# A change to a kernel

A Trainium2 kernel in raw Bass. Each change is traced through the code before it is run; then its result is given, and at the end why.

## The inputs

From the reference program:

~~~python
D_MODEL = 1024
BATCH = 1
SEQ = 128
DEPTH = 2
DEC_BATCH = 1
DEC_SEQ = 512
PAST_LEN = 128
GRID_W = 64
ROPE_THETA = 10000.0
Q_BLOCK = 128
EPS = 1e-6
HEAD_DIM = 64
CHUNK = 128
A_GROUPS = 8
A_GROUP_DIM = 64
A_WIDTH = A_GROUPS * A_GROUP_DIM
B_HEADS = 8
B_KV_HEADS = 2
B_GROUP = B_HEADS // B_KV_HEADS
B_WIDTH = B_HEADS * HEAD_DIM
EV_IN = 2 * A_WIDTH + B_WIDTH + 2 * B_KV_HEADS * HEAD_DIM
EV_SPLITS = (A_WIDTH, 2 * A_WIDTH, 2 * A_WIDTH + B_WIDTH, 2 * A_WIDTH + B_WIDTH + B_KV_HEADS * HEAD_DIM)
EV_OUT = A_WIDTH + B_WIDTH
C_HEADS = 8
C_NOPE = 64
C_ROPE = 32
C_V = 64
C_Q_LORA = 256
C_KV_LORA = 128
C_WIDTH = C_HEADS * C_V
D_WIDTH = 512
D_CONV = 3
OD_IN = C_Q_LORA + C_KV_LORA + C_ROPE + 3 * D_WIDTH
OD_SPLITS = (C_Q_LORA, C_Q_LORA + C_KV_LORA, C_Q_LORA + C_KV_LORA + C_ROPE,
             C_Q_LORA + C_KV_LORA + C_ROPE + D_WIDTH, C_Q_LORA + C_KV_LORA + C_ROPE + 2 * D_WIDTH)
OD_OUT = C_WIDTH + D_WIDTH
N_EXPERTS = 16
EXPERT_FF = 512
~~~

The reference program's inputs, by name, type and shape:

~~~text
x_prompt: float32 [1, 128, 1024]
x_sample: float32 [1, 512, 1024]
c: float32 [1, 1024]
cache_attn_k: float32 [1, 1, 2, 128, 64]
cache_attn_v: float32 [1, 1, 2, 128, 64]
cache_mla_ckv: float32 [1, 1, 128, 128]
cache_mla_krope: float32 [1, 1, 128, 32]
c_ctx: float32 [1024]
w_mod: float32 [2, 1024, 6144]
b_mod: float32 [2, 6144]
norm1: float32 [2, 1024]
norm2: float32 [2, 1024]
ev_w_in: float32 [1, 1024, 1792]
ev_q_norm: float32 [1, 64]
ev_k_norm: float32 [1, 64]
ev_w_s: float32 [1, 8, 128, 128]
ev_b_s: float32 [1, 8, 128]
ev_w_out: float32 [1, 1024, 1024]
od_w_in: float32 [1, 1024, 1952]
od_q_a_norm: float32 [1, 256]
od_kv_a_norm: float32 [1, 128]
od_w_uq: float32 [1, 256, 768]
od_w_ukv: float32 [1, 128, 1024]
od_conv_w: float32 [1, 3, 512]
od_w_out: float32 [1, 1024, 1024]
moe_router: float32 [2, 1024, 16]
moe_w_gate: float32 [2, 16, 1024, 512]
moe_w_up: float32 [2, 16, 1024, 512]
moe_w_down: float32 [2, 16, 512, 1024]
final_norm: float32 [1024]
~~~

## The kernel

This version passes the check below. Parts that the changes do not touch are left out, as marked.

~~~python
from contextlib import ExitStack
import numpy as np
import concourse.bass as bass
from concourse import mybir
F32 = mybir.dt.float32
F32R = mybir.dt.float32r
U32 = mybir.dt.uint32
ALU = mybir.AluOpType
ACT = mybir.ActivationFunctionType
AX = mybir.AxisListType
P = 128
D = 1024
KD = D // P
NL, NC = 512, 128
T = NL + NC
HT = T // 2
NT = T // P
LAYERS = 2
# ... lines 19 to 21 left out
EPS = 1e-6
# ... lines 23 to 25 left out
KEYS = P + T
E = 16
CAP_L, CAP_C = 2 * NL // E, 2 * NC // E
CAP = CAP_L + CAP_C
FF = 512
CTX_ROW, RANKED = 32, 32 + E
NH = NL // 2
TILE_AT = (0, 2, 1, 3, 4)
# ... lines 34 to 36 left out
LAT, CTX = slice(0, NL), slice(NL, T)
GROUPS = (LAT, CTX)
# ... lines 39 to 48 left out
LKEYS = P + NL
PAIRS = HEADS // 2
# ... lines 51 to 65 left out
MOD_AT = {"start": [2, 3, 0, 1], "qk": [4, 5], "first scores": [6, 7], (0, "out"): [8, 9, 10], (0, "rank"): [11, 12],
# ... lines 67 to 77 left out
class PsumPlan:
# ... lines 79 to 82 left out
    def add(self, name, banks, reader, in_order=True):
        assert name not in self.full, name
        self.order.append(name)
        self.full[name] = len(self.order)
        self.reader[name], self.banks[name] = reader, banks
        if in_order:
            self.frees(name)
    def frees(self, name):
        self.count[self.reader[name]] += 1
        self.freed[name] = self.count[self.reader[name]]
# ... lines 93 to 98 left out
    def before(self, name):
        at, found = self.full[name] - 1, []
# ... lines 101 to 107 left out
def plan_psum():
# ... lines 109 to 122 left out
    scale, shift = MOD_AT["start"][:2], MOD_AT["start"][2:]
# ... lines 124 to 128 left out
    for L in range(LAYERS):
# ... lines 130 to 186 left out
        for n in range(len(STEPS) + LAG[L] + 1):
            if n < len(STEPS):
                p.add((L, "S", n), [0, 1, 2, 3], "act")
            if L == 0 and 1 <= n <= len(MOD_AT["first scores"]):
                p.add(("mod turned", MOD_AT["first scores"][n - 1]), [2 * n + 3], "dve")
            if L == 0 and n < len(MOD_AT["first scores"]):
                p.add(("mod rows", MOD_AT["first scores"][n]), [2 * n + 4], "act")
# ... lines 194 to 200 left out
        for m in range(KD):
            p.add((L, "out", m), [2 * (m % 3), 2 * (m % 3) + 1], "dve")
            if m // 2 < len(under):
                p.add(("mod turned" if m % 2 else "mod rows", under[m // 2]), [6 + m % 2], "dve" if m % 2 else "act")
            if m == 0:
                p.add((L, "shift turned"), [7], "act")
            if m == 4:
# ... lines 208 to 220 stand in the diff
        p.add(("mod turned", ranked[0]), [4], "dve", in_order=False)
        p.add(("mod rows", ranked[1]), [7], "act")
        p.add(("mod turned", ranked[1]), [5], "dve", in_order=False)
        if L == LAYERS - 1:
            for t in range(NT):
                p.add(("x out", t), [(6, 0, 2)[t % 3], (7, 1, 3)[t % 3]], "act")
        p.add((L, "gates ctx"), [2], "act")
        p.add((L, "gates"), [1], "dve"), p.add((L, "mirrored"), [3], "dve")
        for c in ranked:
            p.frees(("mod turned", c))
# ... lines 231 to 236 left out
        for b in range(2):
            one((L, "moe", f"ctx{b}"), "dve")
# ... lines 239 to 246 left out
    def piece(key, src, split, used, place=None):
# ... lines 248 to 255 left out
    after = {"va": lambda m: ("va", m, 2), "kv": lambda m: "v", "ckv": lambda m: "kr", "cq": lambda m: ("cq", 1)}
    def chunk(c, places=(None, None)):
        Lc, j = divmod(c, MODS)
        for half in range(2):
# ... lines 260 to 266 left out
    for L in range(LAYERS):
# ... lines 268 to 272 left out
        for kind, at in IN[L]:
# ... lines 274 to 312 left out
def first(e):
    return e if isinstance(e, int) else e[1]
def piece_number(e, what, add=0):
# ... lines 316 to 320 left out
def trunk(nc, a, out):
    plan = plan_psum()
    stream, piece, split_piece = plan_weights(a)
    with ExitStack() as ctx:
        def sb(name, n, dt=F32, rows=P):
            return ctx.enter_context(nc.sbuf_tensor(name, [rows, n], dt))
        def sem(name):
            return ctx.enter_context(nc.semaphore(name))
        xT_ = sb("xT", KD * T)
        stage = sb("stage", SLOTS * PIECE)
# ... lines 331 to 337 stand in the diff
        bcol = sb("bcol", 96)
        sT_ = sb("sT", 2 * KD)
        sP_ = sb("sP", 32 * KD)
        mod_ = sb("mod", LAYERS * 48 * 2)
        amul_ = sb("amul", LAYERS * 2 * 2 * KD)
        mrow = sb("mrow", MODC)
        stat = sb("stat", 16)
        small = sb("small", 320)
        bs = small[0:8, P:2 * P]
        arena = sb("arena", 13568)
        psum = ctx.enter_context(nc.psum_tensor("psum", [P, 8, 512], F32))
# ... lines 349 to 356 left out
        ident, ones_d, blk64 = cst[:, C_ID:C_ID + P], cst[:, C_ONED:C_ONED + P], cst[:, C_BLK:C_BLK + P]
# ... lines 358 to 369 left out
        sq = [arena[:, T * s:T * s + T] for s in range(2)]
# ... lines 371 to 374 left out
        router = router_[:, :].rearrange("p (l k e) -> p l k e", l=LAYERS, k=KD)
        rstd = arena[:, 1280:1920]
        var = sq[1]
# ... lines 378 to 424 left out
        h_sum = [arena[:, at:at + T] for at in [9248 + T * k for k in range(6)] + [6144, 2048]]
        htok = [arena[:, at:at + D] for at in (0, 1024, 4096, 5120, 2688)]
        xs = [t[0:CAP, 1024 + D * s:1024 + D * s + D].bitcast(F32) for t in (h_hi_, h_lo_) for s in range(2)]
        ysb = [arena[0:CAP, 4096 + D * s:4096 + D * s + D] for s in range(2)]
        work, work_both, work_ctx = (arena[rows, 7584:7584 + NH] for rows in (slice(0, 2 * E), slice(0, RANKED), slice(CTX_ROW, RANKED)))
        mirror, lists = arena[0:CAP_L, 7872:7872 + CAP_L], arena[0:CAP_L, 7936:7936 + 4 * E]
        first_wins, index_step = arena[0:CAP_L, 8000:8000 + E], arena[0:CAP_L, 8016:8016 + E]
        sig, hid = arena[0:CAP, 8224:8224 + FF], arena[0:CAP, 8736:8736 + FF]
        aff, aff_e = v3(arena, 8224, NT, E), v3(arena, 8304, NT, E)
# ... lines 434 to 439 stand in the diff
        rowmax, rowsum = arena[:, 9024:9029], arena[:, 9029:9034]
        vals = arena[0:RANKED, 7168:7168 + CAP_L]
        idx = arena[0:RANKED, 7248:7248 + CAP_L].bitcast(U32)
        idxf = arena[0:RANKED, 7328:7328 + CAP_L]
        gates = arena[0:CAP, 7408:7408 + E]
        slots = arena[0:CAP, 7424:7424 + E].bitcast(U32)
        x_hi, x_lo = v3(h_hi_, 0, KD, CAP), v3(h_lo_, 0, KD, CAP)
# ... lines 447 to 455 left out
        xtok = v3(arena, 7552, NT, D)
# ... lines 457 to 462 left out
        gate_turned = small[0:2 * KD, 0:P]
        consts_in, rows_in, x_in, router_in, sel_in, zeroed, zero_out = (
            sem(n) for n in ("consts_in", "rows_in", "x_in", "router_in", "sel_in", "zeroed", "zero_out"))
        psum_full = sem("psum_full")
        freed = {"act": sem("freed_act"), "dve": sem("freed_dve")}
        stage_in = [sem(f"stage_in{s}") for s in range(PLACES)]
# ... lines 469 to 475 stand in the diff
        sq_ready, sq_used, sq_added, h_scaled, h_hi_ready, h_lo_ready = (
            sem(n) for n in ("sq_ready", "sq_used", "sq_added", "h_scaled", "h_hi_ready", "h_lo_ready"))
        proj_norm, head_root_ready = sem("proj_norm"), sem("head_root_ready")
        roped = sem("roped")
        k_swapped, perm_ready = sem("k_swapped"), sem("perm_ready")
        cat_hi, cat_lo = sem("cat_hi"), sem("cat_lo")
        o_hi = sem("o_hi")
        new_out = sem("new_out")
        s_max, s_norm = sem("s_max"), sem("s_norm")
        aff_exp, aff_done, topk_done = (sem(n) for n in ("aff_exp", "aff_done", "topk_done"))
        h_out = [sem(f"h_out{s}") for s in range(NT)]
        mirror_zeroed, mirror_ready = sem("mirror_zeroed"), sem("mirror_ready")
        ranked_ctx, modulated = sem("ranked_ctx"), sem("modulated")
        gate_turned_out, gate_rows_in, gain_rows_in, x_stored = (
            sem(n) for n in ("gate_turned_out", "gate_rows_in", "gain_rows_in", "x_stored"))
        acc_out_in = [sem(f"acc_out_in{t}") for t in range(NT)]
        x_added, x_squared, mean_ready, y_done, y_out = (sem(n) for n in ("x_added", "x_squared", "mean_ready", "y_done", "y_out"))
        gathered = [sem(f"gathered{s}") for s in range(AHEAD)]
        rows_full, rows_hi, rows_lo, silu_done, hid_ready, hidT_full, hidT_hi, hidT_lo, y_ready = (
            sem(n) for n in ("rows_full", "rows_hi", "rows_lo", "silu_done", "hid_ready", "hidT_full", "hidT_hi", "hidT_lo", "y_ready"))
        hid_step = sem("hid_step")
        scattered, acc_in = sem("scattered"), [sem(f"acc_in{b}") for b in range(2)]
        dve_step, squares_joined = sem("dve_step"), sem("squares_joined")
        token_numbers, one_hot_ready, last_added = (sem(n) for n in ("token_numbers", "one_hot_ready", "last_added"))
        def filled(eng, name):
            eng.wait_ge(psum_full, plan.full[name])
        def emptied(eng, name):
            eng.wait_ge(freed[plan.reader[name]], plan.freed[name])
        def bank(name, i=0):
            return psum[:, plan.banks[name][i], :]
        def pair(name, rows=P, n=T):
            b = plan.banks[name][0]
            return psum[0:rows, b:b + 2, :].rearrange("p b n -> p (b n)")[:, 0:n]
# ... lines 509 to 511 left out
        def halves(name, rows=P):
            b = plan.banks[name][0]
            return psum[0:rows, b:b + 2, 0:HT]
        def two(t):
            return t.rearrange("p (b n) -> p b n", b=2)
# ... lines 517 to 555 left out
        def _(sp):
# ... lines 557 to 569 left out
            for L in range(LAYERS):
# ... lines 571 to 582 left out
                def expert_piece(e, what):
                    m, half = piece_number(e, what), int(what[1])
# ... lines 585 to 589 left out
                    if m < SLOTS + len(lent_places):
# ... lines 591 to 594 left out
                        else:
                            filled(sp, (L, "h", NT - 1))
                            if n in OUT_PLACES and L == LAYERS - 1:
                                sp.wait_ge(x_stored, 16 * NT)
# ... lines 599 to 610 left out
                for t in range(NT):
                    sp.wait_ge(rows_shifted, NT * L + t + 1)
# ... lines 613 to 631 left out
            sp.wait_ge(y_out, 16 * NT)
        @block.gpsimd
        def _(pool):
            def add_squares(L, which):
                for k in range(1, KD - 1):
                    pool.wait_ge(sq_ready, SQUARES[L, which] + k + 1)
                    if k >= 2:
                        pool.wait_ge(sq_added, (KD - 2) * ADDED[L, which] + k - 1)
                    nc.gpsimd.tensor_tensor(rstd, rstd, sq[k % 2], ALU.add).then_inc(sq_added, 1)
# ... lines 641 to 647 left out
            pool.wait_ge(router_zeroed, 1)
# ... lines 649 to 657 left out
            def clear(L):
                pool.dma_start(acc_dram[L].rearrange("(p t) (b n) -> p (t b) n", p=P, b=2),
                               zeros.rearrange("p (o n) -> p o n", o=1).to_broadcast([P, 2 * NT, D // 2])).then_inc(zero_out, 16)
            for L in range(LAYERS):
# ... lines 662 to 719 left out
                def scatter(e):
                    pool.wait_ge(y_ready, E * L + e + 1)
                    if e == 0 and L == LAYERS - 1:
                        pool.wait_ge(x_stored, 16 * NT)
# ... lines 724 to 748 left out
        def _(pe):
            squared, added = [0], [0]
            def begin(name):
                for other in plan.before(name):
                    emptied(pe, other)
            def mm(o, w, x, first, last):
                return pe.matmul(o, w, x, start=first, stop=last, skip_group_check=True)
            def norm_sum(name, weights, k, tiles=KD, at=0):
                squared[0] += 1
                pe.wait_ge(sq_ready, squared[0])
                mm(bank(name, 0), weights, sq[(at + k) % 2][:, LAT], k == 0, k == tiles - 1)
                ins = mm(bank(name, 1)[:, 0:NC], weights, sq[(at + k) % 2][:, CTX], k == 0, k == tiles - 1)
                ins.then_inc(sq_used if k < tiles - 1 else psum_full, 1)
# ... lines 762 to 765 left out
            def norm_sum_of_two(name):
# ... lines 767 to 772 left out
                pe.wait_ge(sq_ready, squared[0])
                mm(bank(name, 0), ones_d, sq[(KD - 1) % 2][:, LAT], False, True)
                mm(bank(name, 1)[:, 0:NC], ones_d, sq[(KD - 1) % 2][:, CTX], False, True).then_inc(psum_full, 1)
            def head_sums(name):
                begin(name)
                for m in range(5):
                    squared[0] += 1
                    pe.wait_ge(sq_ready, squared[0])
# ... lines 781 to 804 left out
            def mod_rows(c):
                begin(("mod rows", c))
                for half in range(2):
# ... lines 808 to 812 left out
                    ins.then_inc(psum_full if half else mod_used, 1)
# ... lines 814 to 829 left out
            def weights(key):
# ... lines 831 to 835 left out
            def project(key, names, at=(0, P), h0=None, tiles=tuple(range(KD)), halfway=None):
                hi, lo = weights(key)
                for name, c in zip(names, at):
                    begin(name)
                    for k in tiles:
# ... lines 841 to 845 left out
                        for half in range(2):
                            tk = slice(HT * half, HT * half + HT)
                            ins = passes(bank(name, half)[:, 0:HT], w, (h_hi[:, k, tk], h_lo[:, k, tk]), k == tiles[0], k == tiles[-1])
                    ins.then_inc(psum_full, 1)
            def project_by_rows(key, names, h0):
# ... lines 851 to 853 left out
                for k in range(KD):
                    h_tile(h0 + k + 1)
                    for name, c in zip(names, (0, P)):
                        for half in range(2):
                            tk = slice(HT * half, HT * half + HT)
# ... lines 859 to 864 left out
            pe.transpose(bank("cols")[:, 0:R_END], small[0:R_END, 0:P], ident[0:R_END, 0:R_END]).then_inc(psum_full, 1)
            pe.transpose(bank("bias cols")[:, 0:96], small[0:96, P:2 * P], ident[0:96, 0:96]).then_inc(psum_full, 1)
# ... lines 867 to 869 left out
            scale, shift = MOD_AT["start"][:2], MOD_AT["start"][2:]
# ... lines 871 to 879 left out
            for L in range(LAYERS):
                if L > 0:
                    name = (L, "norm", 0)
                    begin(name)
                    for k in range(JOINED + 1):
                        if k < JOINED:
                            pe.wait_ge(sq_ready, squared[0] + k + 1)
# ... lines 887 to 896 left out
                if L == 0:
                    def project_va(j):
# ... lines 899 to 901 left out
                        for k in range(KD):
                            for b, tiles in enumerate(((0, 1), (2, 3), (4,))):
                                for n, t in enumerate(tiles):
                                    tk = slice(P * t, P * t + P)
# ... lines 906 to 931 left out
                    pe.transpose(bank("cache k")[:, 0:P], small[:, 0:P], ident).then_inc(psum_full, 1)
# ... lines 933 to 936 left out
                    for m in QK_ORDER:
# ... lines 938 to 940 left out
                        mm(bank(name, 1)[:, 0:NC], pick_rows[:, P * m:P * m + P], head_root[:, CTX], True, True).then_inc(psum_full, 1)
# ... lines 942 to 968 left out
                    pe.transpose(bank("new k")[:, 0:P], kT[:, P + NL:KEYS], ident).then_inc(psum_full, 1)
# ... lines 970 to 974 left out
                else:
# ... lines 976 to 980 left out
                    pe.transpose(bank("cache ckv")[:, 0:P], small[:, 0:KVL], ident).then_inc(psum_full, 1)
# ... lines 982 to 993 left out
                    mm(bank("kr rot"), perm_odd, kr[:, P:P + NL], True, True).then_inc(psum_full, 1)
# ... lines 995 to 1018 left out
                    for r in range(2):
                        emptied(pe, ("qr", r))
                        begin(("qr rot", r))
                        mm(bank(("qr rot", r)), perm_odd, qr[:, r, LAT], True, True).then_inc(psum_full, 1)
                    begin("new ckv")
                    pe.transpose(bank("new ckv")[:, 0:P], ckv[:, P + NL:KEYS], ident).then_inc(psum_full, 1)
                    begin("new kr")
                    pe.transpose(bank("new kr")[:, 0:ROPE], kr[0:ROPE, P + NL:KEYS], ident[0:ROPE, 0:ROPE]).then_inc(psum_full, 1)
# ... lines 1027 to 1035 left out
                def scores(i):
# ... lines 1037 to 1039 left out
                    if STEPS[i] is None:
                        parts = [(512 * (j % 2) + P * (j // 2), j, CTX, slice(LKEYS, KEYS)) for j in range(PAIRS)]
                    else:
                        j, t = STEPS[i]
                        tk = slice(P * t, P * t + P)
                        parts = [(0, j, tk, slice(0, 512)), (512, j, tk, slice(512, LKEYS))]
# ... lines 1046 to 1074 left out
                def values(i):
# ... lines 1076 to 1078 left out
                    for n, (half, _) in enumerate(source_of(i)):
                        if n % 4 == 0:
                            emptied(pe, (L, "T", i, n // 4))
                        moving = pT[L][i % 2][:, P * n:P * n + P]
# ... lines 1083 to 1112 left out
                for m in range(KD):
# ... lines 1114 to 1119 left out
                    if m == 0:
                        name = (L, "shift turned")
                        begin(name)
                        pe.transpose(bank(name)[0:2 * KD, 0:P], mod_blocks_of(L, 3), ident).then_inc(psum_full, 1)
                    if m == 4:
                        name = (L, "shift logits")
                        begin(name)
                        pe.wait_ge(router_in, 32)
                        for k in range(KD):
                            g = 32 * (k % 4)
                            ins = mm(bank(name)[g:g + 32, 0:2], router[:, L, k, :], mod[:, L, 3, k, :], k < 4, k >= 4)
                        ins.then_inc(psum_full, 1)
                    if m == 6:
                        name = (L, "shift spread")
                        emptied(pe, (L, "shift logits"))
                        begin(name)
                        pe.wait_ge(fold_ready, 1)
# ... lines 1137 to 1180 stand in the diff
                for n in range(2):
                    both_halves = aff[:, 2 * n:2 * n + 2, :].rearrange("p t e -> p (t e)")
                    ins = pe.transpose(bank((L, "aff"))[0:2 * E, P * n:P * n + P], both_halves, ident)
# ... lines 1184 to 1189 stand in the diff
                turn_mod(ranked[0])
                mod_rows(ranked[1])
                turn_mod(ranked[1])
                if L == LAYERS - 1:
                    for t in range(NT):
                        begin(("x out", t))
                        for k in range(KD):
                            ins = pe.transpose(pair(("x out", t), n=D)[:, P * k:P * k + P], xT[:, k, P * t:P * t + P], ident)
                        ins.then_inc(psum_full, 1)
                pe.wait_ge(ranked_ctx, L + 1)
                begin((L, "gates ctx"))
                both = ident[CTX_ROW:RANKED, CTX_ROW:RANKED]
                mm(bank((L, "gates ctx"))[CAP_L:CAP, 0:E], vals[CTX_ROW:RANKED, 0:CAP_C], both, True, True)
                mm(bank((L, "gates ctx"))[CAP_L:CAP, E:2 * E], idxf[CTX_ROW:RANKED, 0:CAP_C], both, True, True).then_inc(psum_full, 1)
                pe.wait_ge(topk_done, L + 1)
                begin((L, "gates"))
                pe.transpose(bank((L, "gates"))[0:CAP_L, 0:2 * E], vals[0:2 * E, :], ident[0:2 * E, 0:2 * E])
                pe.transpose(bank((L, "gates"))[0:CAP_L, 2 * E:4 * E], idxf[0:2 * E, :], ident[0:2 * E, 0:2 * E]).then_inc(psum_full, 1)
# ... lines 1208 to 1212 left out
                if L == LAYERS - 1:
                    pe.wait_ge(modulated, 1)
                    begin("gate rows")
                    pe.transpose(bank("gate rows")[0:2 * KD, 0:P], mod_blocks_of(L, 5), ident).then_inc(psum_full, 1)
# ... lines 1217 to 1230 left out
                def rows_times(e, what, b):
                    hi, lo = expert_weights(e, what)
                    half = int(what[1])
# ... lines 1234 to 1318 left out
        def _(act):
            squares_used, logs = [0], [0]
            def freeing(ins):
                ins.then_inc(freed["act"], 1)
            def evacuate(name, dst, src, **kw):
                filled(act, name)
                freeing(nc.scalar.activation(dst, src, ACT.Copy, **kw))
            def split(key):
                pc = piece[key]
                act.wait_ge(stage_in[pc["place"]], arrived(pc["p"]))
                if pc["q"] >= SPLITS:
                    used(act, split_piece[pc["q"] - SPLITS])
                if key == ("ckv", 0):
                    (hi, src), (hi4, src4) = spread_key(w_hi, pc)
                    nc.scalar.activation(hi, src, ACT.Copy)
                    nc.scalar.activation(hi4, src4, ACT.Copy).then_inc(hi_ready, 1)
                    return
                nc.scalar.activation(split_slot(w_hi, pc["q"], pc["n"]), slot(pc), ACT.Copy).then_inc(hi_ready, 1)
            def squares_for_pool(L, which, before):
                under = MOD_AT[(L, "out")] if which == 1 else ()
                for k in range(KD):
                    if k == 0 and before is not None:
                        filled(act, before)
                    if k >= 3:
                        act.wait_ge(sq_added, (KD - 2) * ADDED[L, which] + k - 2)
                    emptied(act, x_last(L, which, k))
                    nc.scalar.activation(rstd if k == 0 else sq[k % 2], xT[:, k, :], ACT.Square).then_inc(sq_ready, 1)
                    if (L, which) == (0, 0) and k in (4, 6):
# ... lines 1347 to 1352 stand in the diff
                                 bank(name)[0:2 * KD, 0:P].rearrange("r (a b) -> r b a", b=8))
                        emptied(act, name)
                        for g in range(2):
                            act.dma_start(shift_dram[L, g].rearrange("(b k a) -> k b a", b=8, k=KD),
                                          shift_turned[g:2 * KD:2, :].rearrange("k (b a) -> k b a", b=8)).then_inc(shift_out, 16)
# ... lines 1358 to 1370 stand in the diff
                    for g, grp in enumerate(GROUPS):
                        ins = nc.scalar.activation(h_hi[:, k, grp], hf[k % 2][:, grp], ACT.Identity,
                                                   bias=mod[:, L, 0, k, g:g + 1])
                    ins.then_inc(h_hi_ready, 1)
                    if L == 0 and k == 1:
                        modulation("start", slice(3, None))
                    if L > 0 and k == 3:
                        modulation("next norm", slice(1, 2))
            def modulation(at, part=slice(None)):
                for c in MOD_AT[at][part]:
                    if mod_before(c) is not None:
                        filled(act, ("mod turned", mod_before(c)))
                    evacuate(("mod rows", c), mrow[:, :], bank(("mod rows", c)))
# ... lines 1384 to 1393 left out
            for r, n in ((R_EVQ, "ev_q_norm"), (R_EVK, "ev_k_norm")):
                for half in range(2):
                    act.dma_start(small[r:r + 1, HD * half:HD * half + HD], a[n]).then_inc(rows_in, 16)
            act.dma_start(small[0:96, P:2 * P], a["b_mod"].rearrange("l (k p) -> (l k) p", p=P)).then_inc(rows_in, 16)
            act.preload_act_table_set("natural_log_exp_and_others")
            evacuate("cols", cols[:, 0:R_END], bank("cols")[:, 0:R_END])
            evacuate("bias cols", bcol[:, :], bank("bias cols")[:, 0:96])
            emptied(act, "bias cols")
            for g, r in enumerate((R_C, R_CTX)):
# ... lines 1403 to 1414 stand in the diff
                        emptied(act, x_last(L, 0, k))
# ... lines 1416 to 1422 stand in the diff
                    split(key)
                if L == 0:
                    def evacuate_q(m):
                        evacuate(("q", m), two(qT[:, m, :]), halves(("q", m)))
                    def evacuate_va(j):
                        for b, (t0, n) in enumerate(((0, 2), (2, 2), (4, 1))):
                            evacuate(("va", j, b), va[:, t0:t0 + n, 256 * j:256 * j + 256],
# ... lines 1430 to 1432 left out
                    evacuate("wsT0", arena[:, 12672:12672 + 4 * P], bank("wsT0"))
                    filled(act, "wsT1")
                    nc.scalar.activation(arena[:, 12672 + 4 * P:12672 + 7 * P], bank("wsT1")[:, 0:3 * P], ACT.Copy)
                    freeing(nc.scalar.activation(wsT7, bank("wsT1")[:, 3 * P:4 * P], ACT.Copy))
                    evacuate("pick rows", pick_rows, pair("pick rows", 10, 5 * P), scale=float(HD))
# ... lines 1438 to 1441 left out
                    evacuate("k", two(kT[:, P:KEYS]), halves("k"))
                    evacuate("v", two(vT), halves("v"))
# ... lines 1444 to 1455 left out
                    nc.scalar.activation(head_root, head_var, ACT.Ln).then_inc(log_done, 1)
                    logs[0] += 1
                    act.wait_ge(log_done, logs[0])
                    nc.scalar.activation(head_root, head_root, ACT.Exp, scale=-0.5).then_inc(root_done, 1)
# ... lines 1460 to 1470 left out
                else:
# ... lines 1472 to 1477 left out
                    nc.scalar.activation(sq[0], cq[:, 0, :], ACT.Square).then_inc(sq_ready, 1)
                    nc.scalar.activation(sq[1], cq[:, 1, :], ACT.Square).then_inc(sq_ready, 1)
# ... lines 1480 to 1486 left out
                    nc.scalar.activation(sq[0], ckv[:, P:KEYS], ACT.Square).then_inc(sq_ready, 1)
                    squares_used[0] += 1
                    for name, squared, root in (("cq norm", sq[1], rstd), ("ckv norm", sq[0], rstd_kv)):
                        emptied(act, name)
                        nc.scalar.activation(root, squared, ACT.Ln).then_inc(log_done, 1)
                        logs[0] += 1
                    for n, root in enumerate((rstd, rstd_kv)):
                        act.wait_ge(log_done, logs[0] - 1 + n)
                        nc.scalar.activation(root, root, ACT.Exp, scale=-0.5).then_inc(root_done, 1)
# ... lines 1496 to 1540 left out
                def turned(i):
# ... lines 1542 to 1545 left out
                def head_out(i):
# ... lines 1547 to 1551 left out
                    if STEPS[i] is None:
                        dst, src = h_hi[:, kk:kk + PAIRS, CTX], bank(name).rearrange("p (j n) -> p j n", j=PAIRS)
                    else:
                        dst, src = h_hi[:, kk + STEPS[i][0], LAT], bank(name)
                    nc.scalar.activation(dst, src, ACT.Copy).then_inc(o_hi, 1)
                for n in range(len(STEPS) + LAG[L] + 2):
                    if n - LAG[L] - 2 >= 0:
                        head_out(n - LAG[L] - 2)
                    if n < len(STEPS):
                        exponent(n)
                    if L == 0 and n < len(MOD_AT["first scores"]):
                        modulation("first scores", slice(n, n + 1))
                    if 0 <= n - LAG[L] < len(STEPS):
# ... lines 1565 to 1574 stand in the diff
                def rows_scaled(t):
                    at = TILE_AT[t]
                    evacuate((L, "h", t), htok[t].rearrange("t (k q) -> t k q", k=KD),
                             pair((L, "h", t), n=D).rearrange("t (q k) -> t k q", k=KD), scale=token_root[:, at:at + 1])
                rows_scaled(0)
                evacuate((L, "aff"), work, bank((L, "aff"))[0:2 * E, 0:NH])
                evacuate((L, "aff ctx"), work_ctx[:, 0:NC], bank((L, "aff ctx"))[CTX_ROW:RANKED, 0:NC])
# ... lines 1582 to 1584 left out
                modulation((L, "rank"), slice(0, 1))
                rows_scaled(4)
                modulation((L, "rank"), slice(1, 2))
                if L == LAYERS - 1:
                    for t in range(NT):
                        evacuate(("x out", t), x_out[t], pair(("x out", t), n=D))
# ... lines 1591 to 1594 left out
                filled(act, (L, "gates ctx"))
# ... lines 1596 to 1620 left out
                def gate_silu(e):
                    act.wait_ge(moe_used, piece_number(e, "u1", 6 * n0 + 1))
                    nc.scalar.activation(sig, psum[0:CAP, 4 + first(e) % 2, :], ACT.Silu).then_inc(silu_done, 1)
# ... lines 1624 to 1667 left out
            def root_out_of(n):
                t = TAIL_ORDER[n]
                act.wait_ge(mean_ready, n + 1)
                nc.scalar.activation(root_out[:, t:t + 1], squares_out[:, t:t + 1], ACT.Ln).then_inc(log_done, 1)
                logs[0] += 1
                act.wait_ge(log_done, logs[0])
                nc.scalar.activation(root_out[:, t:t + 1], root_out[:, t:t + 1], ACT.Exp, scale=-0.5).then_inc(root_done, 1)
# ... lines 1675 to 1686 left out
        def _(dve):
            step_count, roots = [0], [0]
            def then(ins):
                step_count[0] += 1
                ins.then_inc(dve_step, 1)
                dve.wait_ge(dve_step, step_count[0])
            def freeing(ins):
                ins.then_inc(freed["dve"], 1)
            def rest(dst, src, hi):
                return nc.vector.tensor_tensor(dst, src, hi.bitcast(F32), ALU.subtract)
            def split(key):
                pc = piece[key]
                dve.wait_ge(hi_ready, pc["q"] + 1)
                if key == ("ckv", 0):
                    for (hi, src), (lo, _) in zip(spread_key(w_hi, pc), spread_key(w_lo, pc)):
                        ins = rest(lo, src, hi)
                    ins.then_inc(lo_ready, 1)
                    return
                rest(split_slot(w_lo, pc["q"], pc["n"]), slot(pc), split_slot(w_hi, pc["q"], pc["n"])).then_inc(lo_ready, 1)
# ... lines 1706 to 1709 left out
            def root_of(name, width=D):
                filled(dve, name)
                freeing(nc.vector.tensor_scalar(var, pair(name), D / width, EPS, ALU.mult, ALU.add))
                split(in_keys(name[0])[0])
                roots[0] += 1
                dve.wait_ge(root_done, roots[0])
                newton(var, rstd)
            def norm(L):
# ... lines 1718 to 1752 left out
            def turned_mod(c):
# ... lines 1754 to 1767 left out
                if j in (3, 9):
                    which, r = (0, R_N1) if j == 3 else (1, R_N2)
# ... lines 1770 to 1772 left out
                    then(ins)
            def modulation(at, part=slice(None)):
                for c in MOD_AT[at][part]:
                    turned_mod(c)
            then(nc.vector.memset(sP_[:, :], 0.0))
            nc.vector.memset(router_[:, :], 0.0).then_inc(router_zeroed, 1)
            dve.wait_ge(consts_in, 16)
            then(nc.vector.memset(pick_, 0.0))
# ... lines 1781 to 1784 left out
            then(nc.vector.tensor_scalar(sT_[:, :], sT_[:, :], 1.0, None, ALU.add))
            then(nc.vector.reciprocal(sT_[:, :], sT_[:, :]))
            for g, r in enumerate((R_C, R_CTX)):
                ins = nc.vector.tensor_tensor(sP[:, :, g], sT[:, :, g], cols[:, r:r + KD], ALU.mult)
            ins.then_inc(silu_ready, 1)
            for b in range(2):
                filled(dve, ("x", f"ctx{b}"))
                freeing(nc.vector.tensor_copy(xT[:, 4 * b:4 * b + 4, CTX], bank(("x", f"ctx{b}")).rearrange("p (k n) -> p k n", k=4)))
# ... lines 1793 to 1798 stand in the diff
                if g < 3:
                    then(ins)
            ins.then_inc(fold_ready, 1)
            modulation("start", slice(0, 2))
            root_of((0, "norm", 0))
            modulation("start", slice(2, 3))
            for L in range(LAYERS):
                keys = in_keys(L)
                norm(L)
                split(keys[1])
                if L > 0:
                    modulation("next norm")
                split(keys[2])
                if L == 0:
                    for key in keys[3:6]:
                        split(key)
                    filled(dve, "qk norm")
                    freeing(nc.vector.tensor_scalar(head_var, pair("qk norm", 10), EPS, None, ALU.add))
                    roots[0] += 1
                    dve.wait_ge(root_done, roots[0])
# ... lines 1819 to 1859 left out
                else:
# ... lines 1861 to 1870 left out
                    dve.wait_ge(root_done, roots[0])
# ... lines 1872 to 1877 left out
                    dve.wait_ge(root_done, roots[0])
# ... lines 1879 to 1985 left out
                for m in range(KD):
                    name = (L, "out", m)
                    filled(dve, name)
                    for src, tk, g in group_halves(name):
                        ins = nc.vector.scalar_tensor_tensor(xT[:, m, tk], src, mod[:, L, 2, m, g:g + 1], xT[:, m, tk], ALU.mult, ALU.add)
                    freeing(ins)
                    if m == 1:
                        split((L, "out", 3))
                    if m % 2 and m // 2 < len(MOD_AT[(L, "out")]):
                        modulation((L, "out"), slice(m // 2, m // 2 + 1))
                    if m == 6:
                        name = (L, "shift spread")
# ... lines 1998 to 2000 left out
                        freeing(nc.vector.tensor_copy(shift_part[:, 4:5, :], both[:, 1]))
                    if L == 0 and m == 5:
                        dve.wait_ge(zero_out, 16)
                    if m >= 3:
                        emptied(dve, (L, "out", m))
                    for k in (range(4) if m == 3 else (m,) if m > 3 else ()):
                        for g, grp in enumerate(GROUPS):
# ... lines 2008 to 2028 stand in the diff
                dve.wait_ge(aff_exp, L + 1)
                then(nc.vector.tensor_reduce(rowsum, aff_e[:, :, :], AX.X, ALU.add))
                then(nc.vector.reciprocal(rowsum, rowsum))
                nc.vector.tensor_tensor(aff[:, :, :], aff_e[:, :, :], rowsum.rearrange("p (t o) -> p t o", o=1).to_broadcast([P, NT, E]), ALU.mult)\
                    .then_inc(aff_done, 1)
                emptied(dve, (L, "aff ctx"))
                for r in range(CAP_L // 8):
                    rows, from_ = (slice(0, RANKED), work_both) if r < CAP_C // 8 else (slice(0, 2 * E), work)
                    c8 = slice(8 * r, 8 * r + 8)
                    then(nc.vector.max(vals[rows, c8], from_))
                    then(nc.vector.max_index(idx[rows, c8], vals[rows, c8], from_))
# ... lines 2040 to 2049 stand in the diff
                high, high_idx, low, low_idx = lists[:, 0:E], lists[:, 2 * E:3 * E], mirrored[:, E:2 * E], mirrored[:, 3 * E:4 * E]
                filled(dve, (L, "mirrored"))
                if L == 0:
                    dve.wait_ge(new_out, 32)
                nc.vector.tensor_tensor(first_wins, high, low, ALU.is_ge)
                then(nc.vector.scalar_tensor_tensor(index_step, high_idx, -float(NH), low_idx, ALU.add, ALU.subtract))
                then(nc.vector.tensor_tensor(index_step, index_step, first_wins, ALU.mult))
                nc.vector.tensor_tensor(gates[0:CAP_L, :], high, low, ALU.max)
                freeing(nc.vector.scalar_tensor_tensor(slots[0:CAP_L, :], index_step, float(NH), low_idx, ALU.add, ALU.add))
# ... lines 2059 to 2138 left out
            def mean_of(n):
                t = TAIL_ORDER[n]
                mean = squares_out[:, t:t + 1]
                dve.wait_ge(x_squared, n + 1)
                nc.vector.tensor_scalar(mean, mean, 1.0 / D, EPS, ALU.mult, ALU.add).then_inc(mean_ready, 1)
            def scale_rows(n):
                t = TAIL_ORDER[n]
                mean, root = squares_out[:, t:t + 1], root_out[:, t:t + 1]
                roots[0] += 1
                dve.wait_ge(root_done, roots[0])
# ... lines 2149 to 2153 left out
                nc.vector.scalar_tensor_tensor(dst, summed_rows(t), root, gain, ALU.mult, ALU.mult).then_inc(y_done, 1)
# ... lines 2155 to 2207 left out
~~~

## The check

Each version is built for the chip and then run in the instruction-level simulator with its race detector on. The run must end, and the outputs must be finite and agree with the reference within bounds. A version can fail by a data race, a semaphore race, a deadlock, NaN or inf, wrong values, a read of memory that it has not written, or a refusal by the build. The simulator fills memory that was never written with NaN and refuses most reads of bytes that still belong to an earlier tile.

## Change 1, to the kernel above

~~~diff
--- before.py
+++ after.py
@@ -208,13 +208,13 @@
                 p.add((L, "shift logits"), [7], "act")
             if m == 6:
                 p.add((L, "shift spread"), [6], "dve")
-        p.add((L, "logits"), [4, 5], "act")
-        p.add((L, "norm", 1), [6], "dve")
-        p.add((L, "logits turned"), [7], "dve")
-        for t in range(3):
+        p.add((L, "logits"), [4], "act"), p.add((L, "logits ctx"), [5], "dve")
+        p.add((L, "logits turned"), [6, 7], "dve")
+        for t in range(2):
             p.add((L, "h", t), [2 * t, 2 * t + 1], "act", in_order=False)
         p.add((L, "aff"), [6], "act", in_order=False), p.add((L, "aff ctx"), [7], "act", in_order=False)
-        p.frees((L, "h", 0)), p.frees((L, "aff")), p.frees((L, "aff ctx")), p.frees((L, "h", 1)), p.frees((L, "h", 2))
+        p.frees((L, "h", 0)), p.frees((L, "aff")), p.frees((L, "aff ctx")), p.frees((L, "h", 1))
+        p.add((L, "h", 2), [4, 5], "act")
         p.add((L, "h", 3), [0, 1], "act")
         p.add(("mod rows", ranked[0]), [6], "act")
         p.add((L, "h", 4), [2, 3], "act")
@@ -331,7 +331,7 @@
         w_hi, w_lo = sb("w_hi", SPLITS * PIECE, F32R), sb("w_lo", SPLITS * PIECE, F32R)
         h_hi_, h_lo_ = sb("h_hi", KD * T, F32R), sb("h_lo", KD * T, F32R)
         router_ = sb("router", LAYERS * KD * 32)
-        fold = sb("fold", E)
+        fold, mean_ = sb("fold", E), sb("mean", 32)
         cst = sb("cst", C_USED)
         cs = sb("cs", 2 * NL)
         cols = sb("cols", R_END + 1)
@@ -434,6 +434,7 @@
         lgT = arena[:, 8384:8384 + T]
         shift_logits = v3(arena, 8384, 2, P)
         shift_part = v3(arena, 13344, NT, E)
+        token_sums = arena[:, 9040:9040 + NT * (E + 1)].rearrange("p (t r) -> p t r", t=NT)
         token_var, token_root = stat[:, 0:NT], stat[:, 8:8 + NT]
         shift_turned = small[0:2 * KD, 0:P]
         shift_rows = [h_hi_[:, 3072 + D * g:3072 + D * g + D].bitcast(F32) for g in range(2)]
@@ -469,7 +470,8 @@
         hi_ready, lo_ready, mod_used, moe_used = (sem(n) for n in ("hi_ready", "lo_ready", "mod_used", "moe_used"))
         silu_ready, silu_exp = sem("silu_ready"), sem("silu_exp")
         pick_ready, cs_in, attn_w_in, cache_v_in, ukv_in = (sem(n) for n in ("pick_ready", "cs_in", "attn_w_in", "cache_v_in", "ukv_in"))
-        router_zeroed, fold_ready = sem("router_zeroed"), sem("fold_ready")
+        router_zeroed, fold_ready, mean_ones, token_var_ready = (
+            sem(n) for n in ("router_zeroed", "fold_ready", "mean_ones", "token_var_ready"))
         shift_out, shift_in, token_root_ready, logits_ready, x_scaled, rows_shifted = (
             sem(n) for n in ("shift_out", "shift_in", "token_root_ready", "logits_ready", "x_scaled", "rows_shifted"))
         log_done, root_done = sem("log_done"), sem("root_done")
@@ -1137,44 +1139,40 @@
                         for g in range(2):
                             ins = mm(bank(name)[:, E * g:E * g + E], shift_logits[:, g, :], fold[:, :], g == 0, g == 1)
                         ins.then_inc(psum_full, 1)
-                name = (L, "logits")
-                begin(name)
-                def logits(tiles):
+                begin((L, "logits"))
+                begin((L, "logits ctx"))
+                def column_group(g, weights, moving, tk, first, last):
+                    o = bank((L, "logits")) if tk is LAT else bank((L, "logits ctx"))[:, 0:NC]
+                    return mm(o[32 * g:32 * g + 32, :], weights, moving[:, tk], first, last)
+                for tiles in ((0, 1, 2, 3), (4, 5, 6)):
                     pe.wait_ge(x_scaled, KD * L + tiles[-1] + 1)
-                    for half in range(2):
-                        tk = slice(HT * half, HT * half + HT)
+                    for tk in GROUPS:
                         for k in tiles:
-                            g = 32 * (k % 4)
-                            ins = mm(bank((L, "logits"), half)[g:g + 32, 0:HT], router[:, L, k, :], h_sum[k][:, tk], k < 4, k >= 4)
-                    return ins
-                def token_sums(squares, first):
-                    for t in range(NT):
-                        at = TILE_AT[t]
-                        ins = mm(bank((L, "norm", 1))[:, at:at + 1], squares[:, P * t:P * t + P], ones_d[:, 0:1], first and t == 0, not first)
-                    return ins
-                logits((0, 1, 2, 3))
-                logits((4, 5, 6))
-                begin((L, "norm", 1))
+                            column_group(k % 4, router[:, L, k, :], h_sum[k], tk, k < 4, k >= 4)
                 added[0] += KD - 2
+                squared[0] += KD
+                pe.wait_ge(mean_ones, 1)
                 pe.wait_ge(sq_added, added[0])
-                token_sums(rstd, True)
-                logits((7,)).then_inc(psum_full, 1)
-                squared[0] += KD
+                pe.wait_ge(x_scaled, KD * (L + 1))
                 pe.wait_ge(sq_ready, squared[0])
-                token_sums(sq[(KD - 1) % 2], False).then_inc(psum_full, 1)
-                emptied(pe, name)
+                for tk in GROUPS:
+                    column_group(3, router[:, L, KD - 1, :], h_sum[KD - 1], tk, False, True)
+                    column_group(0, mean_[:, :], rstd, tk, False, True)
+                    column_group(1, mean_[:, :], sq[(KD - 1) % 2], tk, False, True).then_inc(psum_full, 1)
                 name = (L, "logits turned")
+                emptied(pe, (L, "logits ctx"))
+                emptied(pe, (L, "logits"))
                 begin(name)
                 for t in range(NT):
-                    at = E * TILE_AT[t]
-                    ins = mm(bank(name)[:, at:at + E], lgT[:, P * t:P * t + P], fold[:, :], t == 0, t == NT - 1)
+                    at = P * TILE_AT[t]
+                    ins = pe.transpose(pair(name)[:, at:at + P], lgT[:, P * t:P * t + P], ident)
                 ins.then_inc(psum_full, 1)
                 def turn_tile(t):
                     begin((L, "h", t))
                     for k in range(KD):
                         ins = pe.transpose(pair((L, "h", t), n=D)[:, P * k:P * k + P], h_sum[k][:, P * t:P * t + P], ident)
                     ins.then_inc(psum_full, 1)
-                for t in range(3):
+                for t in range(2):
                     turn_tile(t)
                 pe.wait_ge(aff_done, L + 1)
                 begin((L, "aff"))
@@ -1184,6 +1182,7 @@
                 ins.then_inc(psum_full, 1)
                 begin((L, "aff ctx"))
                 mm(bank((L, "aff ctx"))[CTX_ROW:RANKED, 0:P], aff[:, 4, :], ident, True, True).then_inc(psum_full, 1)
+                turn_tile(2)
                 turn_tile(3)
                 mod_rows(ranked[0])
                 turn_tile(4)
@@ -1347,6 +1346,8 @@
                         modulation("start", slice(k // 2 - 2, k // 2 - 1))
                     if k % 2 == 0 and k // 2 < len(under):
                         modulation((L, "out"), slice(k // 2, k // 2 + 1))
+                    if which == 1 and k == 1:
+                        split((L, "out", 3))
                     if which == 1 and k == 0:
                         name = (L, "shift turned")
                         evacuate(name, shift_turned.rearrange("r (b a) -> r b a", b=8),
@@ -1358,13 +1359,12 @@
                     if which == 1 and k == 4:
                         evacuate((L, "shift logits"), shift_logits,
                                  bank((L, "shift logits"))[:, 0:2].rearrange("p (g o) -> p g o", o=1).to_broadcast([P, 2, P]))
-            def root_of(L, which):
-                emptied(act, (L, "norm", which))
-                squared, root = (var, rstd) if which == 0 else (token_var, token_root)
-                nc.scalar.activation(root, squared, ACT.Ln).then_inc(log_done, 1)
+            def root_of(L):
+                emptied(act, (L, "norm", 0))
+                nc.scalar.activation(rstd, var, ACT.Ln).then_inc(log_done, 1)
                 logs[0] += 1
                 act.wait_ge(log_done, logs[0])
-                nc.scalar.activation(root, root, ACT.Exp, scale=-0.5).then_inc(root_done, 1)
+                nc.scalar.activation(rstd, rstd, ACT.Exp, scale=-0.5).then_inc(root_done, 1)
             def shifted(L):
                 for k in range(KD):
                     act.wait_ge(h_scaled, KD * L + k + 1)
@@ -1403,12 +1403,12 @@
                 nc.scalar.activation(sT[:, :, g], cols[:, r:r + KD], ACT.Exp, scale=-1.0).then_inc(silu_exp, 1)
             squares_for_pool(0, 0, None)
             split(in_keys(0)[0])
-            root_of(0, 0)
+            root_of(0)
             modulation("start", slice(2, 3))
             for L in range(LAYERS):
                 keys = in_keys(L)
                 if L > 0:
-                    filled(act, (L - 1, "norm", 1))
+                    filled(act, (L - 1, "logits ctx"))
                     for k in range(KD):
                         if k >= 6:
                             act.wait_ge(sq_used, squares_used[0] + k - 5)
@@ -1416,7 +1416,7 @@
                         nc.scalar.activation(sq_between[k % 6], xT[:, k, :], ACT.Square).then_inc(sq_ready, 1)
                     squares_used[0] += JOINED
                     split(keys[0])
-                    root_of(L, 0)
+                    root_of(L)
                     modulation("next norm", slice(0, 1))
                 shifted(L)
                 for key in keys[1:3]:
@@ -1565,10 +1565,13 @@
                         turned(n - LAG[L])
                     if n == (7, 4)[L]:
                         split((L, "out", 2))
-                split((L, "out", 3))
                 squares_for_pool(L, 1, (L, "T", len(STEPS) - 1, 2))
-                evacuate((L, "logits"), two(lgT), halves((L, "logits")))
-                root_of(L, 1)
+                evacuate((L, "logits"), lgT[:, LAT], bank((L, "logits")))
+                act.wait_ge(token_var_ready, L + 1)
+                nc.scalar.activation(token_root, token_var, ACT.Ln).then_inc(log_done, 1)
+                logs[0] += 1
+                act.wait_ge(log_done, logs[0])
+                nc.scalar.activation(token_root, token_root, ACT.Exp, scale=-0.5).then_inc(root_done, 1)
                 act.wait_ge(logits_ready, L + 1)
                 nc.scalar.activation(aff_e[:, :, :].rearrange("p t e -> p (t e)"), aff[:, :, :].rearrange("p t e -> p (t e)"),
                                      ACT.Exp).then_inc(aff_exp, 1)
@@ -1793,6 +1796,8 @@
             for k in range(KD):
                 filled(dve, ("x", k))
                 freeing(nc.vector.tensor_copy(xT[:, k, LAT], bank(("x", k))))
+            then(nc.vector.memset(mean_[:, :], 0.0))
+            nc.vector.tensor_copy(mean_[:, E:E + 1], ones_d[:, 0:1]).then_inc(mean_ones, 1)
             for g in range(1, 4):
                 src = fold[:, :] if g > 1 else ident[:, 0:E]
                 ins = nc.vector.tensor_tensor(fold[:, :], src, ident[:, 32 * g:32 * g + E], ALU.add)
@@ -2008,21 +2013,26 @@
                             ins = nc.vector.tensor_scalar(h_sum[k][:, grp], xT[:, k, grp], amul[:, L, 1, k, g:g + 1], None, ALU.mult)
                         ins.then_inc(x_scaled, 1)
                 then(nc.vector.memset(work_ctx[:, NC:NH], -1.0))
-                filled(dve, (L, "norm", 1))
-                freeing(nc.vector.tensor_scalar(token_var, bank((L, "norm", 1))[:, 0:NT], 1.0, EPS, ALU.mult, ALU.add))
+                filled(dve, (L, "logits ctx"))
+                freeing(nc.vector.tensor_copy(lgT[:, CTX], bank((L, "logits ctx"))[:, 0:NC]))
+                name = (L, "logits turned")
+                filled(dve, name)
+                parts = pair(name).rearrange("p (t g r) -> p t r g", t=NT, g=4)[:, :, 0:E + 1, :]
+                freeing(nc.vector.tensor_reduce(token_sums, parts, AX.X, ALU.add))
+                emptied(dve, name)
+                column = token_var.rearrange("p (t o) -> p t o", o=1)
+                nc.vector.tensor_scalar(column, token_sums[:, :, E:E + 1], EPS, None, ALU.add).then_inc(token_var_ready, 1)
                 roots[0] += 1
+                dve.wait_ge(token_var_ready, L + 1)
                 dve.wait_ge(root_done, roots[0])
                 then(nc.vector.tensor_tensor(token_var, token_var, token_root, ALU.mult))
                 then(nc.vector.scalar_tensor_tensor(token_var, token_var, -0.5, token_root, ALU.mult, ALU.mult))
                 nc.vector.scalar_tensor_tensor(token_root, token_var, 1.5, token_root, ALU.add, ALU.mult).then_inc(token_root_ready, 1)
-                name = (L, "logits turned")
-                filled(dve, name)
                 dve.wait_ge(token_root_ready, L + 1)
-                lg = bank(name)[:, 0:NT * E].rearrange("p (t e) -> p t e", t=NT)
+                lg = token_sums[:, :, 0:E]
                 def spread(x):
                     return x.rearrange("p (t o) -> p t o", o=1).to_broadcast([P, NT, E])
-                freeing(nc.vector.tensor_tensor(aff[:, :, :], lg, spread(token_root), ALU.mult))
-                emptied(dve, name)
+                then(nc.vector.tensor_tensor(aff[:, :, :], lg, spread(token_root), ALU.mult))
                 then(nc.vector.tensor_tensor(aff[:, :, :], aff[:, :, :], shift_part, ALU.add))
                 then(nc.vector.tensor_reduce(rowmax, aff[:, :, :], AX.X, ALU.max))
                 nc.vector.tensor_tensor(aff[:, :, :], aff[:, :, :], spread(rowmax), ALU.subtract).then_inc(logits_ready, 1)
@@ -2040,10 +2050,10 @@
                     if r < CAP_L // 8 - 1:
                         then(nc.vector.match_replace(from_, vals[rows, c8], from_, -1.0))
                     if r == CAP_C // 8 - 1:
-                        ctx_idx = idxf[CTX_ROW:RANKED, 0:CAP_C]
-                        then(nc.vector.tensor_copy(ctx_idx, idx[CTX_ROW:RANKED, 0:CAP_C]))
-                        nc.vector.tensor_scalar(ctx_idx, ctx_idx, float(NL), None, ALU.add).then_inc(ranked_ctx, 1)
-                nc.vector.tensor_copy(idxf[0:2 * E, :], idx[0:2 * E, :]).then_inc(topk_done, 1)
+                        found = idx[CTX_ROW:RANKED, 0:CAP_C]
+                        nc.vector.scalar_tensor_tensor(idxf[CTX_ROW:RANKED, 0:CAP_C], found, float(NL), found, ALU.add, ALU.max).then_inc(ranked_ctx, 1)
+                found = idx[0:2 * E, :]
+                nc.vector.scalar_tensor_tensor(idxf[0:2 * E, :], found, 0.0, found, ALU.add, ALU.max).then_inc(topk_done, 1)
                 filled(dve, (L, "gates"))
                 freeing(nc.vector.tensor_copy(lists, bank((L, "gates"))[0:CAP_L, 0:4 * E]))
                 mirrored = bank((L, "mirrored"))[0:CAP_L, :]
~~~

### Trace

1. Hunks in order.
- Plan: "logits" is bank 4 (act), "logits ctx" bank 5 (dve), "logits turned" banks 6 and 7; (L,"norm",1) goes; "h",2 stays on [4, 5] and is now added in order, after "aff ctx".
- Buffers: `mean_` [P, 32]; `token_sums` at arena 9040, 5 × 17 columns.
- Semaphores: `mean_ones`, `token_var_ready`.
- PE: `column_group`, sums of squares folded into the logits, transposes of `lgT`, `turn_tile(2)` after "aff ctx".
- ACT: `split((L, "out", 3))` moves to k == 1; `root_of` serves only norm 0; the layer guard names "logits ctx"; token root code is inline.
- DVE: `mean_` built; `lgT[:, CTX]` copied; `tensor_reduce` over four groups; new `token_var`.
- DVE ranking: `idxf` comes from one `scalar_tensor_tensor` on U32 `idx`.

2. Do plan order and PE order agree? Plan: logits, logits ctx, turned, h0, h1, aff, aff ctx, h2, h3, mod rows, h4. PE issues both logits fills in `for tk in GROUPS`, each trip ending in `.then_inc(psum_full, 1)`, LAT first; then the transposes with one increment, `turn_tile(0)`, `turn_tile(1)`, aff, aff ctx, `turn_tile(2)`, `turn_tile(3)`, `mod_rows`, `turn_tile(4)`. Each name raises the count once, in plan order.

3. Do release counts agree? DVE frees out 6, shift spread, out 7, logits ctx, logits turned, as added. ACT frees logits, then h0 (`rows_scaled(0)`), aff, aff ctx; the plan gives h0, aff, aff ctx, h1, h2, h3, mod rows, h4. The lines between aff ctx and `modulation((L, "rank"), slice(0, 1))` are left out, but they are not in the diff, and the old release sequence was h0, aff, aff ctx, h1, h2, h3: the same.

4. Banks. Logits and logits ctx take 4 and 5 after out 5 is freed (2*(5%3) = 4). Turned takes 6 and 7 after shift spread. h0 takes 0, 1 after out 6; h1 takes 2, 3 after out 7. h2 on 4, 5 follows both logits readers, and PE has already waited `emptied` on each. Aff on 6 follows the reduce on DVE. ACT reading bank 4 while PE finishes bank 5 touches different banks; the Trainium skill's page on PSUM makes bank × quadrant the collision unit. No overlap.

5. Accumulation in `column_group`. For LAT: k = 0..3 start quadrants 0..3 (`k < 4`), k = 4, 5, 6 add into 0, 1, 2; then k = 7 adds into 3, `mean_` × rstd into 0, `mean_` × sq[1] into 1. A start clears the bank's bits only over the quadrants it writes, here one each, by the PSUM page of the Trainium skill, so the groups are independent, and bits from k = 0, 1 are still set when the squares arrive. CTX does the same in bank 5, 128 columns. `tk is LAT` holds since GROUPS contains that object. Output is 32 × 512 fp32, one bank.

6. Does row 16 hold only the mean? `router_` is memset to zero and has 32 columns per k, experts in the first E, so router rows 16..31 give zero. `mean_` is zero except column 16 = ones_d[:, 0:1]. The old code also used ones_d column 0 without another scale (`1.0, EPS`). Thus row 16 of groups 0 and 1 is the two parts and groups 2, 3 give zero. In rows 0..15 `mean_` adds zero. The sum is the mean.

7. Who writes `mean_` first? DVE memsets all 32 columns under `then`, copies column 16 after that wait, and increments `mean_ones`; PE has `pe.wait_ge(mean_ones, 1)`. `ones_d` follows `consts_in`. Closed.

8. Squares. PE waits `sq_added` at added[0] + 6, then `sq_ready` after squared[0] += 8, before reading rstd and sq[1]; `x_scaled` reaches KD*(L+1) for h_sum[7]. All three waits of the old code are still there. Reuse by layer 1 squares is guarded by `filled(act, (L - 1, "logits ctx"))`, the last reader. htok[0] over 0..1024 is written after h0 is full, which is later.

9. `lgT` writers: ACT columns 0..511, DVE 512..639, both waited by `emptied(pe, ...)`. Does DVE hit shift_logits (8384..8640)? CTX lands at 8896..9024; moreover the PE spread read precedes the logits fills, and the TensorE page of the Trainium skill says matmuls complete in program order. All 128 partitions of both banks were written, quadrant by quadrant.

10. Transposes go to 128*TILE_AT[t]: 0, 256, 128, 384, 512; the last falls in bank 7 whole. The reduce views 640 = 5 × 4 × 32 as p t r g, r 0..16, and sums g over X. One PSUM input, three free dims, two banks; the skill's advanced page allows reading several banks in one instruction. Output is 5 × 17. Order by TILE_AT matches the old `token_var` columns and `rows_scaled`'s `token_root[:, at:at + 1]`.

11. `token_sums` spans 9040..9125; rowsum ends at 9034 and h_sum starts at 9248. `hid` (8736..9248) covers it in layer 0's expert work, but layer 1's write follows PE fills far later in PE order. Other arena names are partly left out; nothing printed collides in time.

12. Root handshake: DVE reduces, waits `emptied(dve, name)`, writes `token_var` with `token_var_ready`; ACT waits L+1, does Ln, waits `log_done`, does Exp with `root_done`; DVE waits its own write and then roots[0]. One increment each per layer. `lg` now lies in SBUF and aff's multiply is under `then`. ACT's logits copy precedes its wait, so PE can transpose: no cycle.

13. Moved split: can it deadlock? DVE at m == 1 frees out 1, then waits `hi_ready` for out 3. ACT at k = 0 needs out 0, mod rows and shift turned (PE issues that at m == 0); at k = 1 it needs out 1, freed before DVE's split. Then it splits. Out 3 serves the last m's only, so PE is not held at m = 0 or 1, unless a stage slot for the first "out" chunk awaits out 3's release; the stream lines are left out. hi_ready order among keys is unchanged.

14. Ranking: max(found + 512, found) = found + 512, max(found + 0, found) = found; both far below 2^24, where the Trainium skill has VectorE's fp32 conversion exact. `idx` comes from `max_index` under `then`, r = 1 for context and r = 7 for the rest. Inputs start in the same partition. PE waits `ranked_ctx` and `topk_done`.

15. Nothing found fails on the printed lines. The riskiest new access is the PE read of rstd and sq[1] with `mean_` into open groups, closed by the `sq_added`, `sq_ready` and `mean_ones` waits and by the surviving quadrant bits. What remains open is the stage stream around the moved split. The forecast is a pass.

Verdict before the run: it passes the check (chance of passing: 83 in 100).

### Result

The version passed the check. It also gave the right result on a Trainium2 chip.

## Why change 1 passed

A near version produced NaN or inf:

~~~text
NonfiniteError: psum has 772 nonfinite elements, 1.884765625%
~~~

From that version to this one (the hunks that bear on the fault; 2 others are left out):

~~~diff
--- before.py
+++ after.py
@@ -1567,4 +1568,9 @@
                 squares_for_pool(L, 1, (L, "T", len(STEPS) - 1, 2))
                 evacuate((L, "logits"), lgT[:, LAT], bank((L, "logits")))
+                act.wait_ge(token_var_ready, L + 1)
+                nc.scalar.activation(token_root, token_var, ACT.Ln).then_inc(log_done, 1)
+                logs[0] += 1
+                act.wait_ge(log_done, logs[0])
+                nc.scalar.activation(token_root, token_root, ACT.Exp, scale=-0.5).then_inc(root_done, 1)
                 act.wait_ge(logits_ready, L + 1)
                 nc.scalar.activation(aff_e[:, :, :].rearrange("p t e -> p (t e)"), aff[:, :, :].rearrange("p t e -> p (t e)"),
@@ -2015,6 +2021,12 @@
                 freeing(nc.vector.tensor_reduce(token_sums, parts, AX.X, ALU.add))
                 emptied(dve, name)
-                root = token_root.rearrange("p (t o) -> p t o", o=1)
-                nc.vector.tensor_scalar(root, token_sums[:, :, E:E + 1], EPS, -0.5, ALU.add, ALU.mult).then_inc(token_root_ready, 1)
+                column = token_var.rearrange("p (t o) -> p t o", o=1)
+                nc.vector.tensor_scalar(column, token_sums[:, :, E:E + 1], EPS, None, ALU.add).then_inc(token_var_ready, 1)
+                roots[0] += 1
+                dve.wait_ge(token_var_ready, L + 1)
+                dve.wait_ge(root_done, roots[0])
+                then(nc.vector.tensor_tensor(token_var, token_var, token_root, ALU.mult))
+                then(nc.vector.scalar_tensor_tensor(token_var, token_var, -0.5, token_root, ALU.mult, ALU.mult))
+                nc.vector.scalar_tensor_tensor(token_root, token_var, 1.5, token_root, ALU.add, ALU.mult).then_inc(token_root_ready, 1)
                 dve.wait_ge(token_root_ready, L + 1)
                 lg = token_sums[:, :, 0:E]
~~~

The easiest place to break is the token root. The mean square is now row 16 of the logit groups, which is column 16 once they are turned, and this diff rewrites its path to `token_root`. DVE writes `token_sums[:, :, E:E + 1]` plus EPS into `token_var`. ACT then takes `ACT.Ln` and `ACT.Exp, scale=-0.5`, which is (mean + EPS)^-0.5, and the three DVE lines refine it. `token_var_ready`, `log_done` and `root_done` order the hand-offs.

The near version had neither the ACT block nor the refinement. Its one line used `EPS, -0.5, ALU.add, ALU.mult`, which stores -0.5 × (mean + EPS): a negative factor that grows with the mean square instead of shrinking. The code's arithmetic decides this, with no race needed. `rows_scaled` multiplies the token rows by that factor, so expert inputs grow like the cube of the residual.

The message names only `psum`: 772 elements are 1.884765625% of 40960. That fits 80 × 512 (CAP by FF), the shape ACT reads in `gate_silu`, and equally 128 × 320, a half-width projection. Overflow after this growth is the likely route; neither the instruction nor the layer is named. Apart from the two hunks left out, the other parts are shared with the near version, and the passing run shows them sound in the simulator, with the right result on the chip reported as well.

The trace in hindsight. The forecast was right. Step 12 decided it, following the mean from the reduce through `token_var_ready`, Ln, Exp and `root_done` to the refined root; step 6 showed that row 16 holds only the mean. Step 12 checked the ordering but did not spell out that Ln and Exp with -0.5 give the inverse root, which is exactly what the near version lacked.

The result settles the stage-stream doubt in step 13, which rested on left-out lines, as did the ACT releases in step 3 and the arena neighbours in step 11. Step 6 also relied on the unprinted load of the router columns.

To carry over. When a change moves a normalisation to another place, work out the function that the new operand pair computes, here add then mult against Ln and Exp with -0.5, as well as checking the waits around it.
